# Two residual blocks, gated convolution and gated attention, with squared-ReLU MLPs

A Trainium2 kernel in Tile, and a series of changes to it. Each change is traced through the code, then its result is given.

Weights stream through one ordered list, `pieces`: the sync queue loads each piece into a `wst` or `wst2` tile, ACT and DVE split it into an fp16 high and low part (`whi`/`wlo`, or `whi2`/`wlo2` for the blocked MLP-down pieces), and PE multiplies with three products per term into PSUM banks. Each MLP layer owns 64 pieces: per half, 16 plain ones for `mlp_up` and 16 blocked ones for `mlp_down`, where seven block products replace eight. The pools `first`, `hidden_a`, `attn` and `hidden_b` open and close in turn over the same SBUF bytes, while `wst`, `whi` and `wlo` come from a weight pool that stays open. In this kernel Tile orders the conflicting accesses. A tile gets its slot at its first write, once the earlier tile there has been released by all its accessors.

## The inputs

The reference program's inputs, by name, type and shape:

~~~text
x: float32 [1, 512, 1024]
rel_bias: float32 [32, 16]
norm_mix: float32 [2, 1024]
norm_mlp: float32 [2, 1024]
mlp_w1: float32 [2, 1024, 4096]
mlp_w2: float32 [2, 4096, 1024]
a_w_in: float32 [1, 1024, 3072]
a_conv_w: float32 [1, 3, 1024]
a_w_out: float32 [1, 1024, 1024]
kv_norm: float32 [1024]
w_kv: float32 [1024, 1536]
cmp_pe_k: float32 [32, 64]
cmp_pe_v: float32 [32, 64]
phi_k_w1: float32 [2048, 256]
phi_k_w2: float32 [256, 64]
phi_v_w1: float32 [2048, 256]
phi_v_w2: float32 [256, 64]
b_w_qg: float32 [1, 1024, 1072]
b_w_o: float32 [1, 1024, 1024]
final_norm: float32 [1024]
~~~

## The kernel

This version passes the check below. Parts that the changes do not touch are left out, as marked.

~~~python
import math
from contextlib import ExitStack
import numpy as np
import concourse.bass as bass
import concourse.tile as tile
from concourse import mybir
from concourse._compat import with_exitstack
F32 = mybir.dt.float32
F16 = mybir.dt.float16
AF = mybir.ActivationFunctionType
OP = mybir.AluOpType
PSUM = bass.MemoryType.PSUM
DRAM = bass.MemoryType.DRAM
S, D, F, H, G, DH = 512, 1024, 4096, 16, 4, 64
EPS = 1e-6
SW = 256.0
SW2 = 1024.0
SX = 4.0
SY = 16.0
SR = 16.0
SQ = 64.0
SK = 4.0
SP = 1024.0
SV = 16.0
SO = 16.0
SL = SQ * SK
NEG = -1e30 * SL
PAD = 143
EXT = PAD + S
TW = 528
def onehot_buckets():
    dist = np.arange(S).astype(np.int32)
    logd = np.log(np.maximum(dist, 1).astype(np.float32) / np.float32(16))
    large = 16 + (logd / np.float32(math.log(128 / 16)) * np.float32(16)).astype(np.int32)
    b = np.where(dist < 16, dist, np.minimum(large, 31))
    return (np.arange(32)[:, None] == b[None, :]).astype(np.float32)
@with_exitstack
def body(ctx, tc, x, rel_bias, norm_mix, norm_mlp, mlp_w1, mlp_w2, a_w_in, a_conv_w, a_w_out,
# ... lines 39 to 41 left out
    PE, ACT, DVE, POOL = nc.tensor, nc.scalar, nc.vector, nc.gpsimd
    pool = lambda name, **k: tc.tile_pool(name=name, bufs=1, **k)
# ... lines 44 to 49 left out
    def bank(tag, shape=(128, 512)):
        n = {"a": 2, "b": 2, "c": 2, "d": 1, "e": 1}[tag]
        return psum.tile(list(shape), F32, name=tag, bufs=n)
    def acc():
        turn[0] += 1
        return bank("aabbcc"[turn[0] % 6])
    pieces = []
    def cols(w, c0, n, scale, k0=0, kn=8):
        pieces.append((w[k0 * 128:(k0 + kn) * 128, c0:c0 + n].rearrange("(c p) n -> p c n", p=128),
                       (kn, n), scale))
    def up_pair(w, m):
        v = w.rearrange("(c p) (j m n) -> p c j m n", p=128, j=2, n=128)
        for k in (0, 4):
            pieces.append((v[:, k:k + 4, :, m, :], (4, 256), SW))
    def down_blocks(w, p, half):
        v = w.rearrange("(j c p) n -> c p j n", j=2, p=128)
        for c in range(8 * half, 8 * half + 8, 2):
            pieces.append(([v[c + k, :, :, p * 256:(p + 1) * 256] for k in range(2)], None, SW2))
    def mlp_pieces(layer):
        for half in range(2):
            for p in range(8 * half, 8 * half + 8):
                up_pair(mlp_w1[layer], p)
            for p in range(4):
                down_blocks(mlp_w2[layer], p, half)
    def block(w, c0, scale=SW, k0=0, kn=8):
        for k in range(k0, k0 + kn, 4):
            cols(w, c0, 256, scale, k, 4)
    v = a_w_in[0].rearrange("(c p) (s n) -> c p s n", p=128, s=3)
    for c in range(8):
        pieces.append((v[c, :, :, 0:256], (3, 256), SW))
    for p in range(1, 4):
        for part in (1, 2, 0):
# ... lines 82 to 96 left out
    block(b_w_qg[0], 512)
    block(b_w_qg[0], 768)
    for g in range(0, 4, 2):
        for p in range(4):
            cols(b_w_o[0], p * 256, 256, SW, 2 * g, 4)
    mlp_pieces(1)
    NS, NW, AHEAD, PIECE = 3, 4, 2, 1024
    NS2, NW2, AHEAD2, PIECE2 = 3, 4, 3, 2048
    R_SUMS = ((OP.subtract, 4, 0, 1), (OP.subtract, 5, 2, 4), (OP.subtract, 6, 2, 0), (OP.subtract, 7, 3, 5))
    PRODUCTS = ((1, 1), (3, 3), (5, 5), (6, 6), (4, 4), (7, 2), (2, 7))
    FIRST_PARTS = (1, 2, 0)
    staged, ready = {}, {}
    pos = {"dma": 0, "cv": 0, "use": 0}
    def blocked(i):
        return pieces[i][1] is None
    def load_piece():
        i = pos["dma"]
        if i >= len(pieces):
            return
        src, shape, _ = pieces[i]
        if shape is None:
            t = wk[0].tile([128, PIECE2], F32, name="wst2", bufs=NS2)
            for k, u in enumerate(src):
                nc.sync.dma_start(t[:, k * PIECE:k * PIECE + 512].rearrange("p (j n) -> p j n", j=2), u)
        else:
            t = wpool.tile([128, PIECE], F32, name="wst", bufs=NS)
            a, n = shape
            v = t[:, :a * n].rearrange("p (a n) -> p a n", a=a)
            if len(src.shape) == 4:
                v = v.rearrange("p a (j n) -> p a j n", j=2)
                for j in range(2):
                    nc.sync.dma_start(v[:, :, j], src[:, :, j])
            elif i == 0:
                for part in FIRST_PARTS:
                    nc.sync.dma_start(v[:, part], src[:, part])
            else:
                nc.sync.dma_start(v, src)
        staged[i] = t
        pos["dma"] += 1
    def convert_piece(step=1024):
        i = pos["cv"]
        if i >= len(pieces):
            return
        _, shape, sc = pieces[i]
        t = staged.pop(i)
        pos["cv"] += 1
        if shape is None:
            b = t.rearrange("p (k b n) -> p k b n", k=2, n=128)
            DVE.tensor_tensor(b[:, :, 4], b[:, :, 0], b[:, :, 2], op=OP.add)
            DVE.tensor_tensor(b[:, :, 5:7], b[:, :, 4:0:-3], b[:, :, 1::-1], op=OP.subtract)
            DVE.tensor_tensor(b[:, :, 7], b[:, :, 3], b[:, :, 5], op=OP.subtract)
            hi, lo = (wk[0].tile([128, 2, 7, 128], F16, name=n, bufs=NW2) for n in ("whi2", "wlo2"))
            ACT.activation(hi, b[:, :, 1:], AF.Copy, scale=sc)
            DVE.scalar_tensor_tensor(lo, b[:, :, 1:], sc, hi, op0=OP.mult, op1=OP.subtract)
            ready[i] = (hi, lo)
            yield
        else:
            a, n = shape
            hi = wpool.tile([128, PIECE], F16, name="whi", bufs=NW)
            lo = wpool.tile([128, PIECE], F16, name="wlo", bufs=NW)
            spans = [(s, min(s + step, a * n)) for s in range(0, a * n, step)]
            if i == 0:
                spans = [(n * part, n * part + n) for part in FIRST_PARTS]
            for s, e in spans:
                w = t[:, s:e]
                ACT.activation(hi[:, s:e], w, AF.Copy, scale=sc)
                DVE.scalar_tensor_tensor(lo[:, s:e], w, sc, hi[:, s:e], op0=OP.mult, op1=OP.subtract)
                yield
            r = lambda w: w[:, :a * n].rearrange("p (a n) -> p a n", a=a)
            ready[i] = (r(hi), r(lo))
        while pos["dma"] < len(pieces):
            like = [j for j in range(pos["cv"], pos["dma"]) if blocked(j) == blocked(pos["dma"])]
            if len(like) >= (NS2 if blocked(pos["dma"]) else NS):
                break
            load_piece()
    def next_piece():
        i = pos["use"]
        pos["use"] += 1
        while i not in ready:
            for _ in convert_piece():
                pass
        return ready.pop(i)
    def ahead():
        while pos["cv"] < len(pieces) and pos["cv"] < pos["use"] + (AHEAD2 if blocked(pos["cv"]) else AHEAD):
            yield from convert_piece()
    def drain(gen):
        for _ in gen:
            pass
    first = tc.tile_pool(name="first", bufs=1)
    wk = [first.__enter__()]
    ones = const.tile([128, 1], F32, name="ones")
    DVE.memset(ones, 1.0)
    zero = const.tile([128, 1], F32, name="zero")
    DVE.memset(zero, 0.0)
    eps = const.tile([128, 1], F32, name="eps")
    DVE.memset(eps, EPS)
    idle = wk[0].tile([128, S], F16, name="idle")
    DVE.memset(idle, 0.0)
    def keep_busy(n):
        for _ in range(n):
            PE.matmul(bank("c"), idle[:, 0:128], idle, start=True, stop=True)
    keep_busy(7)
    warm = const.tile([128, 1], F32, name="warm")
    ACT.activation(warm, ones, AF.Square)
    ident = const.tile([128, 128], F32, name="ident")
    nc.sync.dma_start(ident, ident_c)
    vec_in = wk[0].tile([64, 128], F32, name="vec_in")
# ... lines 204 to 208 left out
    xt4 = wk[0].tile([128, 4, D], F32, name="xt")
    xt = [xt4[:, t] for t in range(4)]
    x4 = x[0].rearrange("(t p) d -> p t d", p=128)
    def load_x(c0, c1):
        hs = slice(c0 * 128, c1 * 128)
        nc.sync.dma_start(xt4[:, :, hs], x4[:, :, hs])
    load_x(0, 1)
    load_piece()
    load_x(1, 2)
    load_piece()
    load_x(2, 4)
    load_piece()
    load_x(4, 6)
    onehot = wk[0].tile([32, S], F32, name="onehot")
    nc.gpsimd.dma_start(onehot, onehot_c)
    relb = wk[0].tile([32, H], F32, name="relb")
    nc.gpsimd.dma_start(relb, rel_bias)
    pe_in = wk[0].tile([16, 2, 128], F32, name="pe_in")
    nc.gpsimd.dma_start(pe_in[:, 0], cmp_pe_k.rearrange("(c r) d -> c (r d)", r=2))
    nc.gpsimd.dma_start(pe_in[:, 1], cmp_pe_v.rearrange("(c r) d -> c (r d)", r=2))
    X = const.tile([128, 8, S], F32, name="X")
    vec = const.tile([128, 64], F32, name="vec")
    pv = bank("e")
    vec_turn = PE.transpose(pv[:, 0:64], vec_in, ident[0:64, 0:64])
    ACT.activation(vec[:, 0:40], pv[:, 0:40], AF.Copy, scale=SX)
    ACT.activation(vec[:, 40:64], pv[:, 40:64], AF.Copy)
    gain = {"mix0": 0, "mix1": 8, "mlp0": 16, "mlp1": 24, "kv": 32}
    def new_split(p, name, bufs=1):
        return tuple(p.tile([128, 8, S], F16, name=name + e, bufs=bufs) for e in "hl")
    def split_gain(dst, c, src, gname):
        g = vec[:, gain[gname] + c:gain[gname] + c + 1]
        hi = ACT.activation(dst[0][:, c], src, AF.Copy, scale=g)
        DVE.scalar_tensor_tensor(dst[1][:, c], src, g, dst[0][:, c], op0=OP.mult, op1=OP.subtract)
        return hi
    rstd_root = [None]
    def rstd_of(ss):
        n = ss.shape[1]
        r = work.tile([128, n], F32, name="rs_r", bufs=2)
        rstd_root[0] = ACT.activation(r, ss, AF.Sqrt, bias=eps, scale=1.0 / D)
        a = work.tile([128, n], F32, name="rs_a", bufs=2)
        DVE.tensor_scalar(a, ss, -0.5 / D, -0.5 * EPS, op0=OP.mult, op1=OP.add)
        DVE.reciprocal(r, r)
        t = work.tile([128, n], F32, name="rs_t", bufs=2)
        DVE.tensor_tensor(t, r, r, op=OP.mult)
        DVE.tensor_tensor(t, t, a, op=OP.mult)
        DVE.scalar_tensor_tensor(r, t, 1.5, r, op0=OP.add, op1=OP.mult)
        return r
    def broadcast_rows(r):
        p = bank("e")
        for t in range(4):
            PE.transpose(p[:, t * 128:(t + 1) * 128], r[:, t:t + 1].to_broadcast([128, 128]), ident)
        return p
    def row_tile(p, scale):
        t = work.tile([128, S], F32, name="rb", bufs=3)
        ACT.activation(t, p, AF.Copy, scale=scale)
        return t
    class SumSq:
        def __init__(self):
            self.acc = work.tile([128, S], F32, name="ssacc", bufs=1)
            self.n = 0
        def add(self, src):
            if self.n == 0:
                ACT.activation(self.acc, src, AF.Square)
            else:
                q = work.tile([128, S], F32, name="sq", bufs=1)
                ACT.activation(q, src, AF.Square)
                DVE.tensor_tensor(self.acc, self.acc, q, op=OP.add)
            self.n += 1
        def rstd(self):
            p = bank("d")
            for t in range(4):
                PE.matmul(p[:, t:t + 1], self.acc[:, t * 128:(t + 1) * 128], ones, start=True, stop=True)
            self.r = rstd_of(p[:, 0:4])
    def mm3(ps, w, xs, start, stop):
        PE.matmul(ps, w[0], xs[0], start=start, stop=False)
        PE.matmul(ps, w[0], xs[1], start=False, stop=False)
        PE.matmul(ps, w[1], xs[0], start=False, stop=stop)
    def pair(xs, ps, kn=8, mid=None, convert=True):
        for c in range(kn):
            if c % 4 == 0:
                if c and convert:
                    drain(ahead())
                w = next_piece()
            if c == 5 and mid:
                mid()
            for m in range(2):
                mm3(ps[m], [u[:, c % 4, m * 128:(m + 1) * 128] for u in w], [u[:, c] for u in xs],
                    c == 0, c == kn - 1)
    def ftile(name, bufs=2, n=S):
        return wk[0].tile([128, n], F32, name=name, bufs=bufs)
    def split_to(hi, lo, src, scale=1.0):
        ACT.activation(hi, src, AF.Copy, scale=scale)
        if scale == 1.0:
            DVE.tensor_tensor(lo, src, hi, op=OP.subtract)
        else:
            DVE.scalar_tensor_tensor(lo, src, scale, hi, op0=OP.mult, op1=OP.subtract)
    xs = new_split(wk[0], "x0")
    def x_chunk(c):
        p = bank("de"[c % 2])
        for t in range(4):
            last = PE.transpose(p[:, t * 128:(t + 1) * 128], xt[t][:, c * 128:(c + 1) * 128], ident)
        if c == 0:
            with tc.issue_after(last.ins), tc.issue_after(vec_turn.ins):
                keep_busy(5)
        hi = split_gain(xs, c, p, "mix0")
        DVE.tensor_copy(X[:, c], p)
        return hi
    def x_rstd():
        ss0 = work.tile([128, 4], F32, name="ss0")
        for t in range(4):
            junk = wk[0].tile([128, D], F32, name="junk", bufs=1)
            ACT.activation(junk, xt[t], AF.Square, accum_out=ss0[:, t:t + 1])
        return rstd_of(ss0)
    ys = new_split(wk[0], "y")
    for p in range(4):
        pc, pu, pb = [], [], []
        if p == 0:
            for dst in (pc, pu, pb):
                dst += [acc(), acc()]
            def first_pairs(dst, w, c):
                part = 1 if dst is pc else 2 if dst is pu else 0
                for m in range(2):
                    mm3(dst[m], [u[:, part, m * 128:(m + 1) * 128] for u in w], [u[:, c] for u in xs],
                        c == 0, c == 7)
            hi = [x_chunk(0), x_chunk(1)]
            for c in range(6):
# ... lines 335 to 337 left out
                for dst in (pc, pu, pb):
                    first_pairs(dst, w, c)
                with tc.issue_after(hi[c + 1].ins):
                    drain(ahead())
                hi.append(x_chunk(c + 2))
            with tc.issue_after(hi[5].ins):
                r0 = x_rstd()
            pr = broadcast_rows(r0)
# ... lines 346 to 349 left out
        if p == 1:
            ext = wk[0].tile([H, EXT], F32, name="ext")
            POOL.memset(ext[:, 0:PAD], NEG)
            pe_ = bank("e")
            PE.matmul(pe_[0:H, :], relb, onehot, start=True, stop=True)
            ACT.activation(ext[:, PAD:], pe_[0:H, :], AF.Copy, scale=SL)
            ext_d = dram.tile([H, EXT], F32, name="ext_d")
            nc.scalar.dma_start(ext_d, ext)
            pet = const.tile([128, 2, 16], F32, name="pet")
# ... lines 359 to 362 left out
        for dst in (pc, pu, pb):
            if p:
                dst += [acc(), acc()]
                pair(xs, dst)
            else:
                for k in range(2):
                    first_pairs(dst, ws[k], 6 + k)
            drain(ahead())
            for m in range(2):
                ch = 2 * p + m
                if dst is pc:
                    if m == 0:
                        tmps = []
                    t = ftile("cv_t", 2)
                    DVE.scalar_tensor_tensor(t, pc[m], 1.0 / (SY * SY), rb2, op0=OP.mult, op1=OP.mult)
                    tmps.append(t)
                elif dst is pu:
                    if m == 0:
                        convs = []
# ... lines 382 to 389 left out
                    convs.append(o)
                else:
                    b = ftile("cv_b", 2)
                    DVE.tensor_tensor(b, pb[m], rby, op=OP.mult)
                    DVE.tensor_tensor(b, b, convs[m], op=OP.mult)
                    split_to(ys[0][:, ch], ys[1][:, ch], b)
    def residual_in(ps, ch, scale):
        DVE.scalar_tensor_tensor(X[:, ch], ps, scale, X[:, ch], op0=OP.mult, op1=OP.add)
    xs = new_split(work, "xs")
    ss = SumSq()
    for p in range(4):
        po = [acc(), acc()]
        pair(ys, po)
        if p < 3:
            drain(ahead())
        for m in range(2):
            residual_in(po[m], 2 * p + m, 1.0 / (SY * SW))
            ss.add(X[:, 2 * p + m])
        for m in range(2):
            split_gain(xs, 2 * p + m, X[:, 2 * p + m], "mlp0")
        drain(ahead())
    first.__exit__(None, None, None)
    def mlp_up(xs, ss, rh, half, rb):
        turn[0] = 1
        for p in range(8):
            ph = [acc(), acc()]
            first = p == 0 and half == 0
            pair(xs, ph, mid=ss.rstd if first else None, convert=False)
            if first:
                pr = broadcast_rows(ss.r)
                rb = row_tile(pr, math.sqrt(SR) / (SW * SX))
            t = wk[0].tile([128, 2, S], F32, name="ml_t", bufs=1)
            for m in range(2):
                done = DVE.scalar_tensor_tensor(t[:, m], ph[m], 0.0, rb, op0=OP.max, op1=OP.mult)
            with tc.issue_after(done.ins):
                for _ in range(4 if p == 6 else 2):
                    if pos["cv"] < pos["use"] + 4:
                        drain(convert_piece())
            z = wk[0].tile([128, 8, 256], F32, name="ml_z", bufs=2)
            ACT.activation(z[:, 0:4].rearrange("p (m k) n -> p m (k n)", m=2), t, AF.Square)
            for e, o, a, b in R_SUMS:
                POOL.tensor_tensor(z[:, o], z[:, a], z[:, b], op=e)
            ACT.activation(rh[0][:, p], z[:, 1:8], AF.Copy)
            DVE.tensor_tensor(rh[1][:, p], z[:, 1:8], rh[0][:, p], op=OP.subtract)
        return rb
    def combine(p, acc7, done):
        sc = 1.0 / (SR * SW2)
        P1, P2, P6, P7, P5, P3, P4 = acc7
        X1, X2 = X[:, 2 * p + 1], X[:, 2 * p]
        n1, n2 = slice(256, 512), slice(0, 256)
        both = X[:, 2 * p:2 * p + 2, n2]
        def stt(o, ps, y):
            DVE.scalar_tensor_tensor(o, ps, sc, y, op0=OP.mult, op1=OP.add)
        p1 = wk[0].tile([128, 256], F32, name="dn_p", bufs=1)
        ACT.activation(p1, P1, AF.Copy, scale=sc)
        wv = wk[0].tile([128, 2, 256], F32, name="dn_w", bufs=1)
        stt(wv[:, 1], P6, p1)
        stt(wv[:, 0], P7, wv[:, 1])
        yield
        E = DVE
        stt(X1[:, n1], P2, X1[:, n1])
        E.tensor_tensor(X1[:, n1], X1[:, n1], p1, op=OP.add)
        stt(both, P5[:, None, :].to_broadcast([128, 2, 256]), both)
        yield
        stt(X1[:, n2], P3, X1[:, n2])
        E.tensor_tensor(both, both, wv, op=OP.add)
        stt(X2[:, n1], P4, X2[:, n1])
        E.tensor_tensor(X2[:, n1], X2[:, n1], wv[:, 0], op=OP.add)
        yield
        if done:
            yield from done(p)
    def mlp_down(rh, done, mid=None, last=None):
        post = iter(())
        for p in range(4):
            bk = [bank(g) for g in ("aabb" if p % 2 == 0 else "ccde")]
            acc7 = [bk[i // 2][:, (i % 2) * 256:(i % 2) * 256 + 256] for i in range(7)]
            def product(i, c, w):
                a, b = PRODUCTS[i]
                wh, wl = (u[:, a - 1] for u in w)
                xh, xl = (u[:, c, b - 1] for u in rh)
                other = i % 2 == 1
                PE.matmul(acc7[i], wh, xh, start=c == 0 and not other, stop=False, skip_group_check=other)
                PE.matmul(acc7[i], wh, xl, start=False, stop=False, skip_group_check=other)
                PE.matmul(acc7[i], wl, xh, start=False, stop=c == 7, skip_group_check=other)
            late = last and p == 3
            for c in range(0, 4 if late else 8, 2):
                w = next_piece()
                for k in range(2):
                    for i in range(7):
                        product(i, c + k, [u[:, k] for u in w])
                    if c + k == 5 and mid:
                        mid(p)
                    if k == 0:
                        drain(ahead())
                    next(post, None)
            if late:
                drain(post)
                if mid:
                    mid(p)
                ws = [[u[:, k] for u in w] for w in (next_piece(), next_piece()) for k in range(2)]
                last(acc7, lambda i: [product(i, 4 + k, w) for k, w in enumerate(ws)])
                return
            drain(post)
            post = combine(p, acc7, done)
        drain(post)
    def first_half(hp, xs, ss):
        rh = tuple(hp.tile([128, 8, 7, 256], F16, name=n) for n in ("rh", "rl"))
        rb = mlp_up(xs, ss, rh, 0, None)
        mlp_down(rh, None)
        mlp_up(xs, ss, rh, 1, rb)
        return rh
    xkv, xq = None, None
    with pool("hidden_a") as hp:
        wk[0] = hp
        rh = first_half(hp, xs, ss)
        xkv = new_split(work, "xs")
        ss = SumSq()
        def done_a(p):
            for m in range(2):
                ss.add(X[:, 2 * p + m])
            for m in range(2):
                yield
                split_gain(xkv, 2 * p + m, X[:, 2 * p + m], "kv")
        mlp_down(rh, done_a)
    with pool("attn") as ap:
# ... lines 515 to 518 left out
        KD = ap.tile([128, 2, 2, G, S], F16, name="KD")
        VT = ap.tile([128, 4, 2, 512], F16, name="VT")
        GT = ap.tile([128, 4, 48], F32, name="GT")
        KC = ap.tile([128, 2, G, 32], F16, name="KC")
        VC = ap.tile([128, 2, G, 4, 64], F16, name="VC")
        Qs = {}
        TG, TC = {}, {}
        any_ = const.tile([128, 1], F32, name="any")
        DVE.memset(any_, 1.0)
        DVE.memset(any_[0:31], 0.0)
        hmask = const.tile([128, 4], F32, name="hmask")
# ... lines 530 to 533 left out
        def load_T(g):
            t = ap.tile([128, 4, TW], F32, name="T", bufs=2)
            nc.scalar.dma_start(t, bass.AP(tensor=ext_d.tensor, offset=ext_d.offset + 4 * g * EXT,
                                           ap=[[1, 128], [EXT, 4], [1, TW]]))
            TG[g] = t
            c = ap.tile([128, 4, 32], F32, name="Tc", bufs=4)
            DVE.tensor_copy(c, t[:, :, 0:512:16])
            TC[g] = c
        load_T(0)
        rbk = rbq = rtok = None
        def rows_after_first():
            nonlocal rbk, rbq, rtok
            r = ss.r
            pr = broadcast_rows(r)
            rbk = row_tile(pr, SK / (SW * SX))
            rbq = row_tile(pr, SQ / 8.0 / (SW * SX))
            rtok = ap.tile([128, 2, 4], F32, name="rtok")
            DVE.tensor_scalar(rtok[:, 0], r, SV / (SW * SX), None, op0=OP.mult)
            DVE.tensor_scalar(rtok[:, 1], r, 1.0 / (SW * SX), None, op0=OP.mult)
        def scaled(ps, rb):
            t = ftile("at_s", 3)
            DVE.tensor_tensor(t, ps, rb, op=OP.mult)
            return t
        lead_in = [True]
        def abank():
            return acc() if lead_in[0] else bank("a")
        def gated_pair(xs, mid=None):
            po = [abank(), abank()]
            for half in range(2):
                w = next_piece()
                cv = ahead_fine()
                for c in range(4):
                    if mid and (half, c) == (1, 1):
                        mid()
                    for m in range(2):
                        k = 4 * half + c
                        mm3(po[m], [u[:, c, m * 128:(m + 1) * 128] for u in w], [u[:, k] for u in xs],
                            k == 0, k == 7)
                        next(cv, None)
                        yield
                drain(cv)
            return po
        def ahead_fine():
            while pos["cv"] < min(pos["use"] + AHEAD, len(pieces)):
                yield from convert_piece(512)
        def keys(br):
            po = yield from gated_pair(xkv, ss.rstd if rbk is None else None)
            if rbk is None:
                rows_after_first()
            for m in range(2):
                t = scaled(po[m], rbk)
                for s in range(2):
                    g, r = 2 * m + s, slice(64 * s, 64 * s + 64)
                    o = slice(64 - 64 * s, 128 - 64 * s)
                    ACT.activation(KD[r, br, 0, g], t[r], AF.Copy)
                    ACT.activation(KD[o, br, 0, g], t[r], AF.Copy)
                    DVE.tensor_tensor(KD[r, br, 1, g], t[r], KD[r, br, 0, g], op=OP.subtract)
                    DVE.tensor_tensor(KD[o, br, 1, g], t[r], KD[r, br, 0, g], op=OP.subtract)
                yield
        def values(br):
            ws = [next_piece(), next_piece()]
            cv = ahead_fine()
            b0, b1 = abank(), abank()
            ps = [b0[:, 0:256], b0[:, 256:512], b1[:, 0:256], b1[:, 256:512]]
            for t in range(4):
                for c in range(8):
                    lx = [u[:, c, t * 128:(t + 1) * 128] for u in xkv]
                    w = ws[c // 4]
                    PE.matmul(ps[t], lx[0], w[0][:, c % 4], start=c == 0, stop=False)
                    PE.matmul(ps[t], lx[0], w[1][:, c % 4], start=False, stop=False)
                    PE.matmul(ps[t], lx[1], w[0][:, c % 4], start=False, stop=c == 7)
                    next(cv, None)
                    yield
            drain(cv)
            for t in range(4):
                hi = VT[:, t, 0, br * 256:br * 256 + 256]
# ... lines 610 to 613 left out
        def gates():
            w = next_piece()
            pg = abank()
            for t in range(4):
                for c in range(8):
                    lx = [u[:, c, t * 128:(t + 1) * 128] for u in xq]
                    o = pg[:, t * 48:(t + 1) * 48]
                    PE.matmul(o, lx[0], w[0][:, c], start=c == 0, stop=False)
                    PE.matmul(o, lx[0], w[1][:, c], start=False, stop=False)
                    PE.matmul(o, lx[1], w[0][:, c], start=False, stop=c == 7)
                yield
            for t in range(4):
# ... lines 626 to 630 left out
        def queries(g):
            po = yield from gated_pair(xq)
            q = ap.tile([128, 4, S], F16, name="Q", bufs=3)
            for m in range(2):
                t = scaled(po[m], rbq)
                for s in range(2):
                    h, r = 2 * m + s, slice(64 * s, 64 * s + 64)
                    o = slice(64 - 64 * s, 128 - 64 * s)
                    ACT.activation(q[r, h], t[r], AF.Copy)
                    POOL.tensor_tensor(q[o, h], t[r], q[r, h], op=OP.subtract)
                yield
            Qs[g] = q
        def raw(which):
            po = yield from gated_pair(xkv)
            kr = ap.tile([128, 2, 8, S], F16, name="big", bufs=1)
            DVE.memset(kr[:, :, 4], 0.0)
# ... lines 647 to 650 left out
            for m in range(2):
# ... lines 652 to 655 left out
                hl = ap.tile([128, 2, S], F16, name="kr_hl", bufs=1)
# ... lines 657 to 665 left out
        def phi(which):
            kr = KRs[which]
            ph = [bank("a"), bank("a")]
            for quarter in range(4):
                w = next_piece()
                cv = ahead_fine()
                for c in range(4):
                    cc = 4 * quarter + c
                    at = 64 * (cc % 8) + cc // 8
                    rhs = [kr[:, hl, 0:5, at:at + 31] for hl in range(2)]
                    for m in range(2):
                        o = ph[m][:, 0:155].rearrange("p (g j) -> p g j", g=5)
                        mm3(o, [u[:, c, m * 128:(m + 1) * 128] for u in w], rhs, cc == 0, cc == 15)
                        next(cv, None)
                    yield
                drain(cv)
            hs = ap.tile([128, 2, 2, G, 32], F16, name="phi_h", bufs=1)
            DVE.memset(hs[:, :, :, :, 31:32], 0.0)
            for m in range(2):
                bcol = ap.tile([128, 1], F32, name="phi_b", bufs=2)
                ACT.activation(bcol, ph[m][:, 124:125], AF.Copy, scale=1.0 / (SW * SK))
                t = ap.tile([128, G, 31], F32, name="phi_t", bufs=2)
                ACT.activation(t, ph[m][:, 0:124].rearrange("p (g j) -> p g j", g=4), AF.Silu,
                               bias=bcol, scale=1.0 / (SW * SK))
                split_to(hs[:, m, 0, :, 0:31], hs[:, m, 1, :, 0:31], t, SR)
# ... lines 691 to 693 left out
            if which == 0:
                pk = bank("e")
                w2 = [ap.tile([128, 2, 2, 64], F16, name=f"phi_w2{i}") for i in range(2)]
# ... lines 697 to 704 left out
            else:
                pv = bank("e")
                hd = ap.tile([128, 2, 2, G, 4, 32], F16, name="phi_hd")
# ... lines 708 to 710 left out
                for g in range(4):
                    o = pv[:, g * 64:(g + 1) * 64]
                    for m in range(2):
                        lh = [hd[:, m, i, g].rearrange("p h n -> p (h n)") for i in range(2)]
                        PE.matmul(o, lh[0], w[0][:, m], start=m == 0, stop=False)
                        PE.matmul(o, lh[0], w[1][:, m], start=False, stop=False)
                        PE.matmul(o, lh[1], w[0][:, m], start=False, stop=m == 1)
                for g in range(4):
                    t = ap.tile([128, 4, 64], F32, name="vc_t", bufs=1)
# ... lines 720 to 722 left out
                yield
            drain(ahead())
        done = set()
        oT = {}
        ss2 = SumSq()
        xm = None
        def out_proj(g):
            for p in range(4):
                w = next_piece()
                cv = ahead_fine()
                po = [abank(), abank()]
                for c in range(4):
                    for m in range(2):
                        mm3(po[m], [u[:, c, m * 128:(m + 1) * 128] for u in w], [u[:, 2 * g + c] for u in ot],
                            c == 0, c == 3)
                        next(cv, None)
                        yield
                for m in range(2):
# ... lines 741 to 743 left out
                if g == 2:
                    for m in range(2):
                        split_gain(xm, 2 * p + m, X[:, 2 * p + m], "mlp1")
                drain(cv)
        def marked(name, gen):
            yield from gen
            done.add(name)
        for k in (marked("ks", keys(0)), marked("kw", keys(1)), values(0), values(1), gates(),
                  marked("q0", queries(0))):
            drain(k)
        lead_in[0] = False
        og = {}
        parts = {}
        def add_part(g, qb, t):
            k = (g, qb)
            if g not in og:
                og[g] = ap.tile([128, 4, 256], F32, name="o", bufs=2)
            if k not in parts:
                parts[k] = 1
                return og[g][:, qb], False
            return og[g][:, qb], True
        def finish(g, qb):
            nonlocal ot
            if ot is None:
                o16 = ap.tile([128, 2, 8, S], F16, name="big", bufs=1)
                ot = (o16[:, 0], o16[:, 1])
            p = bank("c")
            for i in range(2):
                PE.transpose(p[:, i * 128:(i + 1) * 128], og[g][:, qb, i * 128:(i + 1) * 128], ident)
            d = [u[:, 2 * g:2 * g + 2, qb * 128:(qb + 1) * 128] for u in ot]
            split_to(d[0], d[1], p[:, 0:256].rearrange("p (i q) -> p i q", i=2))
            if qb == 3:
                done.add(f"o{g}")
        class Item:
            def need(self):
                return []
        obank = {}
        class Full(Item):
            def __init__(self, g, qb, br, h):
                self.g, self.qb, self.br, self.h = g, qb, br, h
                self.nb = qb + 1
                self.nk = 128 * self.nb
            def need(self):
                return [f"q{self.g}"]
            def st0(self):
                g, qb, br, h, nk = self.g, self.qb, self.br, self.h, self.nk
                if (g, qb) not in obank:
                    obank[g, qb] = [None, ap.tile([128, 8], F32, name="l", bufs=3)]
                l = obank[g, qb][1]
                s = bank("b")
                q = Qs[g][:, h, qb * 128:(qb + 1) * 128]
                PE.matmul(s[:, :nk], q, KD[:, br, 0, g, :nk], start=True, stop=False)
                PE.matmul(s[:, :nk], q, KD[:, br, 1, g, :nk], start=False, stop=True)
                lg = ftile("at_s", 3)
                mn = ap.tile([128, 1], F32, name="at_m", bufs=3)
                lo = 128 * qb + PAD
                DVE.tensor_tensor_reduce(lg[:, :nk], s[:, :nk], TG[g][:, h, lo:lo - nk:-1], -1.0 / SL, 3e38,
                                         OP.add, OP.min, mn)
                self.p = ftile("at_p", 3)
                ACT.activation(self.p[:, :nk], lg[:, :nk], AF.Exp, bias=mn, scale=-1.0,
                               accum_out=l[:, br * 4 + h:br * 4 + h + 1])
            def st1(self):
                pt = bank("c")
                for b in range(self.nb):
                    PE.transpose(pt[:, b * 128:(b + 1) * 128], self.p[:, b * 128:(b + 1) * 128], ident)
                self.pt = [ap.tile([128, S], F16, name=n, bufs=3) for n in ("at_ph", "at_pl")]
                self.ps = pt[:, :self.nk]
                ACT.activation(self.pt[0][:, :self.nk], self.ps, AF.Copy, scale=SP)
            def st2(self):
                DVE.scalar_tensor_tensor(self.pt[1][:, :self.nk], self.ps, SP, self.pt[0][:, :self.nk],
                                         op0=OP.mult, op1=OP.subtract)
            def st3(self):
                g, qb, br, h = self.g, self.qb, self.br, self.h
                ob = obank[g, qb]
                if ob[0] is None:
                    ob[0] = bank("d")
                o = ob[0][:, (br * 4 + h) * 64:(br * 4 + h) * 64 + 64]
                vc = slice(br * 256 + g * 64, br * 256 + g * 64 + 64)
                for b in range(self.nb):
                    ph, pl = (u[:, b * 128:(b + 1) * 128] for u in self.pt)
                    PE.matmul(o, ph, VT[:, b, 0, vc], start=b == 0, stop=False)
                    PE.matmul(o, ph, VT[:, b, 1, vc], start=False, stop=False)
                    PE.matmul(o, pl, VT[:, b, 0, vc], start=False, stop=b == self.nb - 1)
                self.last = br == 1 and h == 3
                if self.last:
                    rl = ap.tile([128, 8], F32, name="rl", bufs=2)
# ... lines 830 to 833 left out
                    t = ap.tile([128, 2, 256], F32, name="o_t", bufs=1)
# ... lines 835 to 844 left out
            def st4(self):
                if self.last and self.second:
                    finish(self.g, self.qb)
        class Cmp(Item):
            def __init__(self, g, qb):
                self.g, self.qb = g, qb
                self.n = 8 * qb + 8
            def need(self):
                return [f"q{self.g}", "cmp"]
            def st0(self):
# ... lines 855 to 860 left out
                lg = ap.tile([128, 4, 32], F32, name="c_s", bufs=2)
# ... lines 862 to 864 left out
                mx = ap.tile([128, 4], F32, name="c_m", bufs=2)
# ... lines 866 to 868 left out
                self.p = ap.tile([128, 4, 32], F32, name="c_p", bufs=3)
# ... lines 870 to 872 left out
                self.l = ap.tile([128, 4], F32, name="c_l", bufs=5)
                DVE.tensor_reduce(self.l, self.p[:, :, :n], axis=mybir.AxisListType.X, op=OP.add)
            def st1(self):
                pt = bank("c")
                PE.transpose(pt[:, 0:128], self.p.rearrange("p h n -> p (h n)"), ident)
                self.pt = [ap.tile([128, 128], F16, name=n, bufs=3) for n in ("c_ph", "c_pl")]
                self.ps = pt[:, 0:128]
                ACT.activation(self.pt[0], self.ps, AF.Copy, scale=SP)
            def st2(self):
                DVE.scalar_tensor_tensor(self.pt[1], self.ps, SP, self.pt[0], op0=OP.mult, op1=OP.subtract)
            def st3(self):
# ... lines 884 to 889 left out
                rl = ap.tile([128, 4], F32, name="rlc", bufs=2)
# ... lines 891 to 897 left out
                if second:
                    t = ap.tile([128, 256], F32, name="oc_t", bufs=2)
# ... lines 900 to 904 left out
            def st4(self):
                if self.second:
                    finish(self.g, self.qb)
        def full(g):
            return [Full(g, qb, br, h) for qb in range(4) for br in range(2) for h in range(4)]
        def cmps(g):
            return [Cmp(g, qb) for qb in range(4)]
        items = full(0) + full(1) + cmps(0) + cmps(1) + full(2) + cmps(2) + cmps(3) + full(3)
        def background():
            yield from raw(0)
            yield from marked("q1", queries(1))
            yield from phi(0)
            yield from raw(1)
            yield from marked("cmp", phi(1))
            yield from marked("q2", queries(2))
            yield from marked("q3", queries(3))
            while "o1" not in done:
                yield "wait"
            yield from out_proj(0)
        bg = background()
        def run_bg(n):
            for _ in range(n):
                if next(bg, "end") in ("wait", "end"):
                    return
# ... lines 929 to 960 left out
    with pool("hidden_b") as hp:
        wk[0] = hp
        rh = first_half(hp, xs, ss)
        xt = [work.tile([128, 2, D], F32, name=n) for n in ("xsh", "xsl")]
        xt = [xt[t // 2][:, t % 2] for t in range(4)]
        fng = [work.tile([128, S], F32, name="rb", bufs=3) for _ in range(2)]
# ... lines 967 to 969 left out
        ssf = work.tile([128, 4, 5], F32, name="ssf")
        DVE.memset(ssf, 0.0)
        def gains(p, n=2):
            return fng[p // 2][:, (p % 2) * 256:(p % 2) * 256 + n * 128]
        def square(v, t, k):
            junk = hp.tile([128, 2, S], F32, name="ml_t", bufs=1)[:, 0, 0:v.shape[1]]
            ACT.activation(junk, v, AF.Square, accum_out=ssf[:, t, k:k + 1])
        def turn_tokens(ps, t, tiles):
            for m, ch in enumerate(tiles):
                PE.transpose(ps[:, m * 128:(m + 1) * 128], X[:, ch, t * 128:(t + 1) * 128], ident)
        def token_major(p, h, tag):
            ps = bank(tag)
            for i in range(2):
                turn_tokens(ps[:, i * 256:(i + 1) * 256], 2 * h + i, (2 * p, 2 * p + 1))
            for i in range(2):
                t = 2 * h + i
                v, o = ps[:, i * 256:(i + 1) * 256], xt[t][:, p * 256:(p + 1) * 256]
                square(v, t, p)
                ACT.activation(o, v, AF.Copy)
                POOL.tensor_tensor(o, o, gains(p), op=OP.mult)
        def mid_b(p):
            if p:
                for h in range(2):
                    token_major(p - 1, h, "a" if p % 2 else "c")
        def done_b(p):
            yield
        def stats(h):
            sst = work.tile([128, 2], F32, name="sst", bufs=2)
            DVE.tensor_reduce(sst, ssf[:, 2 * h:2 * h + 2], axis=mybir.AxisListType.X, op=OP.add)
            return rstd_of(sst)
        def put(t):
            nc.sync.dma_start(out[0, t * 128:(t + 1) * 128, :], xt[t])
        def last_b(acc7, product):
# ... lines 1003 to 1006 left out
            def stt(o, ps, y):
                DVE.scalar_tensor_tensor(o, ps, sc, y, op0=OP.mult, op1=OP.add)
            p1 = hp.tile([128, 256], F32, name="dn_p", bufs=1)
            wv = hp.tile([128, 2, 256], F32, name="dn_w", bufs=1)
# ... lines 1011 to 1070 left out
_INS = ["x", "rel_bias", "norm_mix", "norm_mlp", "mlp_w1", "mlp_w2", "a_w_in", "a_conv_w", "a_w_out",
        "kv_norm", "w_kv", "cmp_pe_k", "cmp_pe_v", "phi_k_w1", "phi_k_w2", "phi_v_w1", "phi_v_w2",
        "b_w_qg", "b_w_o", "final_norm"]
_OUTS = [((1, 512, 1024), "float32")]
def kernel(**inputs):
# ... lines 1076 to 1082 left out
    for name in _INS + list(consts):
# ... lines 1084 to 1086 left out
        args.append(nc.dram_tensor(key, a.shape, _mybir.dt.from_np(a.dtype), kind="ExternalInput").ap())
    for i, (shape, dt) in enumerate(_OUTS):
        args.append(nc.dram_tensor(f"out_{i}_dram", shape, getattr(_mybir.dt, dt), kind="ExternalOutput").ap())
# ... lines 1090 to 1094 left out
~~~

## The check

Each version is built for the chip and then run in the instruction-level simulator with its race detector on. The run must end, and the outputs must be finite and agree with the reference within bounds. A version can fail by a data race (a PSUM bank conflict among them), a semaphore race, a deadlock, NaN or inf, wrong values, a read of memory that it has not written, or a refusal by the build. The simulator fills memory that was never written with NaN and refuses most reads of bytes that still belong to an earlier tile. Tile gives a tile its slot at its first write; tiles of one tag take their slots in the order in which the code first writes them, while other ready work may be reordered; a deadlock over slots is found when the kernel is built.

## Change 1, to the kernel above

~~~diff
--- before.py
+++ after.py
@@ -106,13 +106,13 @@
     PRODUCTS = ((1, 1), (3, 3), (5, 5), (6, 6), (4, 4), (7, 2), (2, 7))
     FIRST_PARTS = (1, 2, 0)
     staged, ready = {}, {}
-    pos = {"dma": 0, "cv": 0, "use": 0}
+    use = [0]
+    to_load, to_convert = ({k: [i for i, u in enumerate(pieces) if (u[1] is None) == k] for k in (False, True)}
+                           for _ in range(2))
     def blocked(i):
         return pieces[i][1] is None
-    def load_piece():
-        i = pos["dma"]
-        if i >= len(pieces):
-            return
+    def load_piece(kind=False):
+        i = to_load[kind].pop(0)
         src, shape, _ = pieces[i]
         if shape is None:
             t = wk[0].tile([128, PIECE2], F32, name="wst2", bufs=NS2)
@@ -132,14 +132,14 @@
             else:
                 nc.sync.dma_start(v, src)
         staged[i] = t
-        pos["dma"] += 1
-    def convert_piece(step=1024):
-        i = pos["cv"]
-        if i >= len(pieces):
-            return
+    def fill(kind):
+        while to_load[kind] and sum(blocked(j) == kind for j in staged) < (NS2 if kind else NS):
+            load_piece(kind)
+    def convert_piece(kind, step=1024):
+        i = to_convert[kind].pop(0)
         _, shape, sc = pieces[i]
+        fill(kind)
         t = staged.pop(i)
-        pos["cv"] += 1
         if shape is None:
             b = t.rearrange("p (k b n) -> p k b n", k=2, n=128)
             DVE.tensor_tensor(b[:, :, 4], b[:, :, 0], b[:, :, 2], op=OP.add)
@@ -164,21 +164,17 @@
                 yield
             r = lambda w: w[:, :a * n].rearrange("p (a n) -> p a n", a=a)
             ready[i] = (r(hi), r(lo))
-        while pos["dma"] < len(pieces):
-            like = [j for j in range(pos["cv"], pos["dma"]) if blocked(j) == blocked(pos["dma"])]
-            if len(like) >= (NS2 if blocked(pos["dma"]) else NS):
-                break
-            load_piece()
+        fill(kind)
     def next_piece():
-        i = pos["use"]
-        pos["use"] += 1
+        i = use[0]
+        use[0] += 1
         while i not in ready:
-            for _ in convert_piece():
-                pass
+            drain(convert_piece(blocked(i)))
         return ready.pop(i)
     def ahead():
-        while pos["cv"] < len(pieces) and pos["cv"] < pos["use"] + (AHEAD2 if blocked(pos["cv"]) else AHEAD):
-            yield from convert_piece()
+        for kind in (False, True):
+            while to_convert[kind] and to_convert[kind][0] < use[0] + (AHEAD2 if kind else AHEAD):
+                yield from convert_piece(kind)
     def drain(gen):
         for _ in gen:
             pass
@@ -418,13 +414,18 @@
             if first:
                 pr = broadcast_rows(ss.r)
                 rb = row_tile(pr, math.sqrt(SR) / (SW * SX))
+            if p == 0:
+                for _ in range(2):
+                    drain(convert_piece(False))
             t = wk[0].tile([128, 2, S], F32, name="ml_t", bufs=1)
             for m in range(2):
                 done = DVE.scalar_tensor_tensor(t[:, m], ph[m], 0.0, rb, op0=OP.max, op1=OP.mult)
             with tc.issue_after(done.ins):
-                for _ in range(4 if p == 6 else 2):
-                    if pos["cv"] < pos["use"] + 4:
-                        drain(convert_piece())
+                if p < 6:
+                    for _ in range(2):
+                        drain(convert_piece(False))
+                if 2 <= p < 6:
+                    drain(convert_piece(True))
             z = wk[0].tile([128, 8, 256], F32, name="ml_z", bufs=2)
             ACT.activation(z[:, 0:4].rearrange("p (m k) n -> p m (k n)", m=2), t, AF.Square)
             for e, o, a, b in R_SUMS:
@@ -574,8 +575,8 @@
                 drain(cv)
             return po
         def ahead_fine():
-            while pos["cv"] < min(pos["use"] + AHEAD, len(pieces)):
-                yield from convert_piece(512)
+            while to_convert[False] and to_convert[False][0] < use[0] + AHEAD:
+                yield from convert_piece(False, 512)
         def keys(br):
             po = yield from gated_pair(xkv, ss.rstd if rbk is None else None)
             if rbk is None:
~~~

It replaces the single `pos` order with separate load and convert lists for plain and blocked pieces, and gives `mlp_up` a fixed schedule of conversions of each kind. Two things are to be checked: whether every `wst2` tile that `fill(True)` loads is converted before the `wk[0]` pool holding it closes, and whether the unguarded `convert_piece(False)` calls in `mlp_up` keep within the `NW` slots of `whi` and `wlo`.

Let L and M be `use[0]` at the start of the two MLP layers. Layer 0's blocked pieces are L+16 to L+31 and L+48 to L+63; the next is M+16. In the last `mlp_down` of `hidden_a`, the `fill(True)` after a conversion tests, besides an empty list, only the count against `NS2 = 3`. After L+61, L+62 and L+63 it loads M+16, M+17 and M+18 into `wst2` of `hidden_a`. Layer 1 converts them, into `whi2` and `wlo2` of `hidden_b`.

The plain counts hold. `mlp_up` converts L+2p+4 and L+2p+5 into the slots of L+2p and L+2p+1, which the pair just issued reads.

`attn` opens over the bytes of `hidden_a`, so its tiles wait for those three. `keys(0)` fills both `a` banks (`turn[0]` 18 and 19), and `scaled` cannot empty them into `at_s`. `values(1)`, at turns 24 and 25, wants `a` and stops. Its two `ws` pieces and two converted ahead fill the four `whi` slots; behind them the three `wst` slots fill. M+16 waits for `hidden_b`, `hidden_b` for `attn`, and `attn` for M+16.

Verdict: it deadlocks.

Result: the version deadlocked.

~~~text
DeadlockException: Deadlock detected!
Tile a_4858 (needed by I-4860, InstMatmult from kernel.py::603) is waiting for a slot of tag 'a' (without tag= or offset=, a tile's tag is its name) of pool 'psum' (bufs=2); all of that tag's slots are held by a_4538, a_4539.
Tile whi_5086 (needed by I-5088, InstActivation from kernel.py::162) is waiting for a slot of tag 'whi' (without tag= or offset=, a tile's tag is its name) of pool 'weights' (bufs=4); all of that tag's slots are held by whi_4741, whi_4755, whi_4863, whi_4872.
Tile wst_5098 (needed by I-5099, InstDMACopy from kernel.py::133) is waiting for a slot of tag 'wst' (without tag= or offset=, a tile's tag is its name) of pool 'weights' (bufs=3); all of that tag's slots are held by wst_4767, wst_4870, wst_4884.
[cut]
~~~

## Change 2, to the kernel above

~~~diff
--- before.py
+++ after.py
@@ -308,7 +308,7 @@
         for t in range(4):
             last = PE.transpose(p[:, t * 128:(t + 1) * 128], xt[t][:, c * 128:(c + 1) * 128], ident)
         if c == 0:
-            with tc.issue_after(last.ins), tc.issue_after(vec_turn.ins):
+            with tc.issue_after(last.ins):
                 keep_busy(5)
         hi = split_gain(xs, c, p, "mix0")
         DVE.tensor_copy(X[:, c], p)
@@ -414,17 +414,19 @@
         for p in range(8):
             ph = [acc(), acc()]
             first = p == 0 and half == 0
-            pair(xs, ph, mid=ss.rstd if first else None, convert=False)
+            pair(xs, ph, mid=ss.rstd if first else None)
             if first:
                 pr = broadcast_rows(ss.r)
                 rb = row_tile(pr, math.sqrt(SR) / (SW * SX))
+            if p == 0:
+                for _ in range(2):
+                    drain(convert_piece())
             t = wk[0].tile([128, 2, S], F32, name="ml_t", bufs=1)
             for m in range(2):
                 done = DVE.scalar_tensor_tensor(t[:, m], ph[m], 0.0, rb, op0=OP.max, op1=OP.mult)
             with tc.issue_after(done.ins):
-                for _ in range(4 if p == 6 else 2):
-                    if pos["cv"] < pos["use"] + 4:
-                        drain(convert_piece())
+                for _ in range(2 if p < 7 else 1):
+                    drain(convert_piece())
             z = wk[0].tile([128, 8, 256], F32, name="ml_z", bufs=2)
             ACT.activation(z[:, 0:4].rearrange("p (m k) n -> p m (k n)", m=2), t, AF.Square)
             for e, o, a, b in R_SUMS:
~~~

It drops the `vec_turn` edge on `keep_busy(5)`, lets `pair` convert inside `mlp_up`, and replaces the guarded conversions there with fixed counts. Two things are to be checked: whether each `whi` or `wlo` slot a conversion waits for is freed by matmuls that do not depend on that conversion, and whether the blocked pieces converted before `mlp_down` fit the `NW2` slots of `whi2` and `wlo2`.

Let L be `pos["use"]` when `mlp_up` starts; `pos["cv"]` is then at L+2. In p = 0 the call at c = 4 converts L+2, and the two loops convert L+3 to L+6. Each p from 1 to 6 converts pieces L+2p+5 and L+2p+6, and `ahead()` then finds `cv` past its bound. With `NW = 4`, piece j takes the slots of j-4. For L+2p+5 that is L+2p+1, read by the pair just issued. For L+2p+6 it is L+2p+2, read by the first four chunks of the next pair. Those matmuls need L+2p+2, already converted, and banks emptied by work traced earlier. Neither needs L+2p+6.

The plain pieces end at L+15. p = 5 converts L+16, p = 6 two more and p = 7 one: L+16 to L+19, four tiles for `NW2 = 4`. `mlp_down` converts L+20 with `use` at L+18, after the matmuls of L+16, and leaves `cv` two ahead, so half 1 starts from the same state.

The dropped edge ordered only `keep_busy` matmuls, whose banks nobody reads.

Verdict: it passes the check.

Result: the version passed the check.

## Change 3, to the kernel above

~~~diff
--- before.py
+++ after.py
@@ -106,13 +106,14 @@
     PRODUCTS = ((1, 1), (3, 3), (5, 5), (6, 6), (4, 4), (7, 2), (2, 7))
     FIRST_PARTS = (1, 2, 0)
     staged, ready = {}, {}
-    pos = {"dma": 0, "cv": 0, "use": 0}
+    use = [0]
+    layer_end = [0]
+    to_load, to_convert = ({k: [i for i, u in enumerate(pieces) if (u[1] is None) == k] for k in (False, True)}
+                           for _ in range(2))
     def blocked(i):
         return pieces[i][1] is None
-    def load_piece():
-        i = pos["dma"]
-        if i >= len(pieces):
-            return
+    def load_piece(kind=False):
+        i = to_load[kind].pop(0)
         src, shape, _ = pieces[i]
         if shape is None:
             t = wk[0].tile([128, PIECE2], F32, name="wst2", bufs=NS2)
@@ -132,14 +133,15 @@
             else:
                 nc.sync.dma_start(v, src)
         staged[i] = t
-        pos["dma"] += 1
-    def convert_piece(step=1024):
-        i = pos["cv"]
-        if i >= len(pieces):
-            return
+    def fill(kind):
+        while (to_load[kind] and sum(blocked(j) == kind for j in staged) < (NS2 if kind else NS)
+               and not (kind and to_load[kind][0] > layer_end[0])):
+            load_piece(kind)
+    def convert_piece(kind, step=1024):
+        i = to_convert[kind].pop(0)
         _, shape, sc = pieces[i]
+        fill(kind)
         t = staged.pop(i)
-        pos["cv"] += 1
         if shape is None:
             b = t.rearrange("p (k b n) -> p k b n", k=2, n=128)
             DVE.tensor_tensor(b[:, :, 4], b[:, :, 0], b[:, :, 2], op=OP.add)
@@ -164,21 +166,17 @@
                 yield
             r = lambda w: w[:, :a * n].rearrange("p (a n) -> p a n", a=a)
             ready[i] = (r(hi), r(lo))
-        while pos["dma"] < len(pieces):
-            like = [j for j in range(pos["cv"], pos["dma"]) if blocked(j) == blocked(pos["dma"])]
-            if len(like) >= (NS2 if blocked(pos["dma"]) else NS):
-                break
-            load_piece()
+        fill(kind)
     def next_piece():
-        i = pos["use"]
-        pos["use"] += 1
+        i = use[0]
+        use[0] += 1
         while i not in ready:
-            for _ in convert_piece():
-                pass
+            drain(convert_piece(blocked(i)))
         return ready.pop(i)
     def ahead():
-        while pos["cv"] < len(pieces) and pos["cv"] < pos["use"] + (AHEAD2 if blocked(pos["cv"]) else AHEAD):
-            yield from convert_piece()
+        for kind in (False, True):
+            while to_convert[kind] and to_convert[kind][0] < use[0] + (AHEAD2 if kind else AHEAD):
+                yield from convert_piece(kind)
     def drain(gen):
         for _ in gen:
             pass
@@ -418,13 +416,19 @@
             if first:
                 pr = broadcast_rows(ss.r)
                 rb = row_tile(pr, math.sqrt(SR) / (SW * SX))
+            if p == 0:
+                fill(True)
+                for _ in range(2):
+                    drain(convert_piece(False))
             t = wk[0].tile([128, 2, S], F32, name="ml_t", bufs=1)
             for m in range(2):
                 done = DVE.scalar_tensor_tensor(t[:, m], ph[m], 0.0, rb, op0=OP.max, op1=OP.mult)
             with tc.issue_after(done.ins):
-                for _ in range(4 if p == 6 else 2):
-                    if pos["cv"] < pos["use"] + 4:
-                        drain(convert_piece())
+                if p < 6:
+                    for _ in range(2):
+                        drain(convert_piece(False))
+                if 1 <= p < 5:
+                    drain(convert_piece(True))
             z = wk[0].tile([128, 8, 256], F32, name="ml_z", bufs=2)
             ACT.activation(z[:, 0:4].rearrange("p (m k) n -> p m (k n)", m=2), t, AF.Square)
             for e, o, a, b in R_SUMS:
@@ -493,6 +497,7 @@
             post = combine(p, acc7, done)
         drain(post)
     def first_half(hp, xs, ss):
+        layer_end[0] = use[0] + 63
         rh = tuple(hp.tile([128, 8, 7, 256], F16, name=n) for n in ("rh", "rl"))
         rb = mlp_up(xs, ss, rh, 0, None)
         mlp_down(rh, None)
@@ -574,8 +579,8 @@
                 drain(cv)
             return po
         def ahead_fine():
-            while pos["cv"] < min(pos["use"] + AHEAD, len(pieces)):
-                yield from convert_piece(512)
+            while to_convert[False] and to_convert[False][0] < use[0] + AHEAD:
+                yield from convert_piece(False, 512)
         def keys(br):
             po = yield from gated_pair(xkv, ss.rstd if rbk is None else None)
             if rbk is None:
~~~

It splits loading and conversion into one list per piece kind, bounds blocked loads by `layer_end`, and fixes the conversion counts in `mlp_up`. Two things are to be checked: whether the `layer_end` test keeps each `wst2` load in the pool where it is converted, and whether each `convert_piece` call finds its piece in `to_convert` and `staged`.

`layer_end[0]` is 0 until `first_half` sets it to `use[0] + 63`. With L as that `use[0]`, the layer's pieces are L to L+63 and its blocked ones L+16 to L+31 and L+48 to L+63. `wk[0] = hp` stands before `first_half`, so `fill(True)` at `p == 0` loads L+16 to L+18 into the open hidden pool. Once L+63 is loaded, the head of `to_load[True]` lies above `layer_end`. `hidden_a` thus closes with no blocked piece staged.

Both lists of a kind keep one order, and `fill(kind)` precedes `staged.pop(i)`: piece i is staged already, or heads `to_load` and is within `layer_end`. `ahead()`, or `ahead_fine()` before layer 1, supplies two plain pieces of each half and `mlp_up` makes 2 + 12 more, which is the 16 of the half; even layer 1's last half has these 14 left in `to_convert`.

The slots hold too. L+2p+4 and L+2p+5 replace L+2p and L+2p+1, read by the pair just issued. Four blocked conversions at p = 1 to 4 meet `NW2 = 4`, and `mlp_down` converts the fifth after L+16's matmuls.

Verdict: it passes the check.

Result: the version passed the check.

## Change 4, on top of change 3

~~~diff
--- before.py
+++ after.py
@@ -417,7 +417,6 @@
                 pr = broadcast_rows(ss.r)
                 rb = row_tile(pr, math.sqrt(SR) / (SW * SX))
             if p == 0:
-                fill(True)
                 for _ in range(2):
                     drain(convert_piece(False))
             t = wk[0].tile([128, 2, S], F32, name="ml_t", bufs=1)
@@ -427,7 +426,7 @@
                 if p < 6:
                     for _ in range(2):
                         drain(convert_piece(False))
-                if 1 <= p < 5:
+                if 2 <= p < 6:
                     drain(convert_piece(True))
             z = wk[0].tile([128, 8, 256], F32, name="ml_z", bufs=2)
             ACT.activation(z[:, 0:4].rearrange("p (m k) n -> p m (k n)", m=2), t, AF.Square)
~~~

It removes the explicit `fill(True)` at `p == 0` and moves the four blocked conversions in `mlp_up` from `p` 1–4 to 2–5. Two things are to be checked: whether the `fill(kind)` call inside `convert_piece` stages the first blocked piece before `staged.pop(i)`, and whether the four `whi2` and `wlo2` tiles get slots without waiting on `mlp_down` matmuls that need them.

Let L be `use[0]` when `first_half` starts, so `layer_end[0]` is L+63. At p = 2 of half 0, `convert_piece(True)` takes L+16 from `to_convert[True]` and calls `fill(kind)`. No blocked piece is staged, and the head of `to_load[True]` is also L+16, below `layer_end`. Three loads, L+16 to L+18, fill the `NS2 = 3` slots of `wst2` in the open hidden pool. Only then does `staged.pop(i)` run. In half 1 the `fill` calls after the conversions of L+29, L+30 and L+31 have already staged L+48, L+49 and L+50.

p = 2 to 5 make four conversions, L+16 to L+19. The pool is fresh, so they take the four `NW2` slots and wait for no matmul of `mlp_down`. There `ahead()` converts L+20 when `use[0]` is L+18; it takes L+16's slot, and all products of L+16 are already issued.

In half 1, L+48 to L+51 take the slots of L+28 to L+31. Their readers are the products of `p` = 3 in half 0's `mlp_down`, which read only half 0's pieces and `rh`. No slot waits on its own successor.

Verdict: it passes the check.

Result: the version passed the check.

## Change 5, on top of change 4

~~~diff
--- before.py
+++ after.py
@@ -412,22 +412,14 @@
         for p in range(8):
             ph = [acc(), acc()]
             first = p == 0 and half == 0
-            pair(xs, ph, mid=ss.rstd if first else None, convert=False)
+            pair(xs, ph, mid=ss.rstd if first else None)
             if first:
                 pr = broadcast_rows(ss.r)
                 rb = row_tile(pr, math.sqrt(SR) / (SW * SX))
-            if p == 0:
-                for _ in range(2):
-                    drain(convert_piece(False))
+            drain(ahead())
             t = wk[0].tile([128, 2, S], F32, name="ml_t", bufs=1)
             for m in range(2):
-                done = DVE.scalar_tensor_tensor(t[:, m], ph[m], 0.0, rb, op0=OP.max, op1=OP.mult)
-            with tc.issue_after(done.ins):
-                if p < 6:
-                    for _ in range(2):
-                        drain(convert_piece(False))
-                if 2 <= p < 6:
-                    drain(convert_piece(True))
+                DVE.scalar_tensor_tensor(t[:, m], ph[m], 0.0, rb, op0=OP.max, op1=OP.mult)
             z = wk[0].tile([128, 8, 256], F32, name="ml_z", bufs=2)
             ACT.activation(z[:, 0:4].rearrange("p (m k) n -> p m (k n)", m=2), t, AF.Square)
             for e, o, a, b in R_SUMS:
~~~

It replaces the fixed conversion counts in `mlp_up` with `ahead()`, called within and after `pair`, and drops the `issue_after(done.ins)` ordering. Two things are to be checked: whether conversions issued in mid-accumulation get `whi` and `wlo` slots without waiting on matmuls that depend on them, and whether `ahead()` has each blocked piece loaded and converted in the open `wk[0]` pool before `mlp_down` reads it.

Let L be `use[0]` when a layer's first `mlp_up` starts, with L and L+1 converted. `AHEAD` is 2, so `ahead()` at c = 4 of pair p (up to 6), with `use[0]` at L+2p+1, converts L+2p+2; the call after the pair converts L+2p+3. With `NW = 4` they take the slots of L+2p-2 and L+2p-1. Both were read by pair p-1, or by the output projection at p = 0 (half 1, 32 pieces on, takes there the slots of half 0's last two plain pieces, read by its pair 7), and all those matmuls are issued earlier. The second half of the running accumulation needs L+2p+1, which is ready.

`AHEAD2` is 3, so L+16 is converted after pair 6, at `use[0]` = L+14. Its `fill(True)` loads L+16 to L+18 with `wk[0]` set to the hidden pool. L+17 and L+18 follow in pair 7, L+19 after `mlp_down` takes L+16: four tiles for `NW2 = 4`. L+20 reuses L+16's slot after its products.

`layer_end` is L+63, so `hidden_a` closes with no blocked piece staged; layer 1's are loaded in `hidden_b`. The removed `issue_after(done.ins)` carried no data: Tile orders `t`, `whi` and `wlo` by their accesses.

Verdict: it passes the check.

Result: the version passed the check.

## Change 6, on top of change 4

~~~diff
--- before.py
+++ after.py
@@ -134,8 +134,7 @@
                 nc.sync.dma_start(v, src)
         staged[i] = t
     def fill(kind):
-        while (to_load[kind] and sum(blocked(j) == kind for j in staged) < (NS2 if kind else NS)
-               and not (kind and to_load[kind][0] > layer_end[0])):
+        while to_load[kind] and sum(blocked(j) == kind for j in staged) < (NS2 if kind else NS):
             load_piece(kind)
     def convert_piece(kind, step=1024):
         i = to_convert[kind].pop(0)
~~~

It removes the `layer_end` condition from `fill`, so blocked loads are limited by the number of staged pieces and `NS2`. Two things are to be checked: whether each `staged` blocked piece is converted while the pool that supplied its `wst2` tile is open, and whether the first `fill(True)` of each MLP layer runs with `wk[0]` set to that layer's hidden pool.

Let L and M be the first pieces of the two MLP layers. `fill(True)` now stops at `NS2 = 3` staged blocked pieces or an empty list. Layer 0's last conversions, L+61, L+62 and L+63, run in `mlp_down` inside `hidden_a`. Each leaves room for one load, and the heads of `to_load[True]` are M+16, M+17 and M+18. Their `wst2` tiles belong to `hidden_a`, but their conversion writes `whi2` and `wlo2` of `hidden_b`.

Layer 0's first `fill(True)`, at p = 2, does run with `wk[0]` set to `hidden_a`. For layer 1 the first load has already been made, in the wrong pool.

The printed tiles of `hidden_a` and `attn` need about 131 and 120 KiB per partition, together above the 224 KiB that the Trainium skill's SBUF page gives, so `attn` reuses the bytes and waits. `keys(0)` holds both `a` banks because `scaled` cannot write `at_s`. `values(1)` needs `a`; its two `ws` pieces and two more hold all four `whi` slots, and all three `wst` slots fill behind. M+16 needs `hidden_b`, which follows `attn`, which waits for M+16.

Verdict: it deadlocks.

Result: the version deadlocked.

~~~text
DeadlockException: Deadlock detected!
Tile a_4858 (needed by I-4860, InstMatmult from kernel.py::605) is waiting for a slot of tag 'a' (without tag= or offset=, a tile's tag is its name) of pool 'psum' (bufs=2); all of that tag's slots are held by a_4538, a_4539.
Tile whi_5086 (needed by I-5088, InstActivation from kernel.py::163) is waiting for a slot of tag 'whi' (without tag= or offset=, a tile's tag is its name) of pool 'weights' (bufs=4); all of that tag's slots are held by whi_4741, whi_4755, whi_4863, whi_4872.
Tile wst_5098 (needed by I-5099, InstDMACopy from kernel.py::134) is waiting for a slot of tag 'wst' (without tag= or offset=, a tile's tag is its name) of pool 'weights' (bufs=3); all of that tag's slots are held by wst_4767, wst_4870, wst_4884.
[cut]
~~~
